# A change to a kernel

A Trainium2 kernel in raw Bass. Each change is traced through the code before it is run; then its result is given, and at the end why.

## The inputs

From the reference program:

~~~python
D_MODEL = 1024
BATCH = 1
SEQ = 256
DEPTH = 1
GLA_HEADS = 4
GLA_DK = 128
GLA_DV = 256
GLA_RANK = 16
GLA_TAU = 16.0
GLA_CHUNK = 64
GLA_QK = GLA_HEADS * GLA_DK
GLA_V = GLA_HEADS * GLA_DV
SGU_GROUPS = 8
SGU_CH = D_MODEL // SGU_GROUPS
SGU_W = SGU_GROUPS * SGU_CH
SGU_CHUNK = 128
PEER_HEADS = 8
PEER_NKEYS = 128
PEER_NEXP = PEER_NKEYS * PEER_NKEYS
PEER_DQ = 256
PEER_TOPK = 16
PEER_BLOCK = 128
EPS = 1e-6
IN_SIZES = (GLA_QK, GLA_QK, GLA_V, GLA_V, GLA_RANK, SGU_W, SGU_W, D_MODEL, D_MODEL)
IN_WIDTH = sum(IN_SIZES)
IN_SPLITS = [int(s) for s in np.cumsum(IN_SIZES)[:-1]]
DEPTH_2 = 2
GRID_W = 64
CTX_LEN = 256
ROPE_THETA = 10000.0
Q_BLOCK = 128
MLA_HEADS = 4
MLA_Q_RANK = 256
MLA_KV_RANK = 128
MLA_NOPE = 64
MLA_ROPE = 32
MLA_V = 64
DIFF_HEADS = 4
DIFF_QK = 32
DIFF_V = 2 * DIFF_QK
GQA_HEADS = 8
GQA_KV_HEADS = 2
GQA_DIM = 64
GQA_GROUP = GQA_HEADS // GQA_KV_HEADS
MIX_WIDTH = MLA_HEADS * MLA_V + DIFF_HEADS * DIFF_V + GQA_HEADS * GQA_DIM
def setup_inputs(seed=0):
    out = dict(first_inputs(seed))
    for name, value in second_inputs(seed + 1).items():
        if name != "x":
            out[name + "_2"] = value
    return out
def setup_inputs(seed=0):
    import zlib
    import numpy as np
    out = dict(_drawn_inputs(seed))
    spreads = {}
    factors = {'b_ada': 4.124,
     'norm1_w': 8.0,
     'w_alpha_up': 2.741,
     'b_alpha': 8.0,
     'gla_norm_w': 8.0,
     'sgu_ln_w': 8.0,
     'sgu_ln_b': 8.0,
     'sgu_b': 8.0,
     'norm2_w': 8.0,
     'peer_w_q': 8.0,
     'peer_keys1': 8.0,
     'peer_keys2': 8.0,
     'peer_down': 8.0,
     'peer_up': 8.0,
     'final_norm_w': 2.899,
     'g_attn_pre_2': 2.919,
     'g_mla_q_2': 8.0,
     'g_mla_kv_2': 6.572,
     'lambda_q2_2': 4.18,
     'lambda_k2_2': 7.059,
     'g_diff_sub_2': 24.616,
     'g_gqa_q_2': 8.0,
     'g_gqa_k_2': 8.0,
     'g_ffn_post_2': 2.893,
     'g_attn_post_2': 4.615,
     'lambda_q1_2': 8.0,
     'lambda_k1_2': 8.0}
    for name, (base, spread) in spreads.items():
        noise = np.random.default_rng([zlib.crc32(name.encode()), seed]).standard_normal(out[name].shape)
        drawn = base * np.exp(spread * noise) if base else spread * noise
        out[name] = __import__('jax').numpy.asarray(drawn.astype(out[name].dtype))
    for name, factor in factors.items():
        out[name] = (out[name] * factor).astype(out[name].dtype)
    return out
~~~

## The kernel

This version passes the check below. Parts that the changes do not touch are left out, as marked.

~~~python
import itertools
from contextlib import ExitStack
import numpy as np
import concourse.bass as bass
from concourse import mybir
ALU = mybir.AluOpType
ACT = mybir.ActivationFunctionType
AX = mybir.AxisListType
F32 = mybir.dt.float32
F32R = mybir.dt.float32r
U32 = mybir.dt.uint32
P = 128
# ... lines 13 to 18 left out
NSPL = 3
# ... lines 20 to 35 left out
for _name, _w in [("ident", 128), ("iota", 128), ("cosS", 32), ("sinS", 32), ("cosL", 64), ("sinL", 64), ("half", 20)]:
# ... lines 37 to 56 left out
    def at(self, *key):
        return self.known.get(key, ("start", 1)) if self.counting else self.known[key]
class Engine:
    def __init__(self, e, name, points):
        self.e, self.name, self.points = e, name, points
        self.stage, self.own, self.passed = "start", None, {}
    def wait_ge(self, *at):
        for p in at:
            if p is not None and self.passed.get(p[0], 0) < p[1]:
                self.passed[p[0]] = p[1]
                self.e.wait_ge(self.points.sem(p[0]), p[1])
# ... lines 68 to 191 left out
def make_plan():
# ... lines 193 to 195 left out
    last = ada_steps(l1, range(48))
# ... lines 197 to 276 left out
    side = weave(ffn_steps(0, 1), last[:24])
    plan += weave(out0[1:2] + out0[4:] + pre_steps(0, 0), side[:-14]) + side[-14:] + [("mods", 1, "a")]
    kv1 = qkv_steps(1, 1, False)
    ffn = weave(ffn_steps(0, 0)[:-3], last[24:]) + [("mods", 1, "f")]
# ... lines 281 to 293 left out
    return plan + out_steps(1, 0) + pre_steps(1, 0) + ffn_steps(1, 0) + [("done",)]
# ... lines 295 to 299 left out
ORDER, CHUNKS = [], {}
# ... lines 301 to 304 left out
IS_SPLIT = [k[0] not in ("ada", "ada2") for k in ORDER]
SPLITS = [n for n in range(len(ORDER)) if IS_SPLIT[n]]
SPLIT_NO = {n: k for k, n in enumerate(SPLITS)}
PASSED = list(itertools.accumulate(IS_SPLIT))
def lead(n):
    return min(SPLITS[min(PASSED[n] - 1 + LEAD, len(SPLITS) - 1)], n + NRAW) + 1 if PASSED[n] else n + LEAD + 1
def program(nc, dram, out_d, xs_d, as_d, vec_d, T):
    with ExitStack() as st:
# ... lines 313 to 318 left out
        SPL = sb("SPL", NSPL * 2048, F32R)
# ... lines 320 to 339 left out
        def source(key):
# ... lines 341 to 343 left out
            lo, hi = key[-1]
            return a[:, lo:hi]
        def width(n):
            return ORDER[n][-1][1] - ORDER[n][-1][0]
        def raw(n):
            return RAW[:, (n % NRAW) * 1024:(n % NRAW) * 1024 + width(n)]
        def split(n):
            z = (SPLIT_NO[n] % NSPL) * 2048
            return SPL[:, z:z + width(n)], SPL[:, z + 1024:z + 1024 + width(n)]
# ... lines 353 to 402 left out
        S = [room(1024) for _ in range(3)]
# ... lines 404 to 455 left out
        for l, s in ((0, 0), (0, 1), (1, 0), (1, 1)):
# ... lines 457 to 465 left out
            if (l, s) != (1, 1):
                q["QM3"], q["QD3"], q["QG3"] = q_views(l, s)
                W = 256 if s else 512
                for name, a, end in ROWS[(l, s)]:
# ... lines 470 to 474 left out
                    assert a <= end
# ... lines 476 to 486 left out
        def turned(l, s, n, i):
            q = QS[(l, s)]
            c = slice(i * P, (i + 1) * P)
# ... lines 490 to 509 left out
        def score_in(l, s, n):
            kind, h, i, u = UNITS[n]
            q, kv, c = QS[(l, s)], kv_of(l, s), slice(i * P, (i + 1) * P)
            if kind == 0:
                return q["QM3"][0:96, h, c], [v[0][0:96, h] for v in kv]
            if kind == 1:
                d = 2 * h + u
                r = slice(32 * (d % 4), 32 * (d % 4) + 32)
                return q["QD3"][r, d // 4, c], [v[1][r, d // 4] for v in kv]
            r = slice(64 * (h % 2), 64 * (h % 2) + 64)
# ... lines 520 to 565 left out
        def sync_program(e):
            sp = Engine(e, "sp", T)
            for n, key in enumerate(ORDER):
                if n >= NRAW:
                    if IS_SPLIT[n - NRAW]:
                        sp.wait_ge(T.at("hi", n - NRAW), T.at("lo", n - NRAW))
                    else:
                        sp.wait_ge(T.at("times", n - NRAW))
                e.dma_start(raw(n), source(key)).then_inc(*T.up(f"raw{n % NRAW}", 16, [("raw", n)]))
# ... lines 575 to 580 left out
        def gpsimd_program(e):
# ... lines 582 to 584 left out
            def power(out, a, n, *key):
                pool.wait_ge(T.at("rs_a", *key))
                e.tensor_tensor(out, a, con["half"][:, 0:n], ALU.pow).then_inc(*pool.up(("rs_p",) + key))
# ... lines 588 to 595 left out
            def sil2(l):
                if l == 0:
                    pool.wait_ge(T.at("full", ("g", 63)), T.at("kept", NA - 3), T.at("hl", ("peer", NA - 2)),
                                 T.at("hl", ("peer", NA - 1)))
# ... lines 600 to 646 left out
                pool.wait_ge(T.at("full", ("av", l, s, 5)) if k == "a" else T.at("scaled", ("op", l, s, 3)))
                row_of((l, s, k), QS[(l, s)]["gB"])
            def mod_rows(l, s):
                pool.wait_ge(T.at("full", ("av", l, 0, 5)))
                for n in ("A", "B"):
                    row_of((l, s, "f", n), NORM[(l, s, "f")][n + "r"])
            def c_in():
                pool.wait_ge(T.at("mul", ("peer", 99)), T.at("saved"))
                row_of("peer", gB2)
                load("x3", R[:, 0:2048], xs_d[:, :])
                load("xc", LX[1], dram["ctx"].rearrange("b (i p) d -> p (b i) d", p=P))
                load("srow", srow, dram["rows"][4096:4736].partition_broadcast(P))
                load("fn", fn, dram["rows"][3072:4096].partition_broadcast(P))
            def nT(t, i, k):
                if (i, k) == (1, 1) and t[2:] == ("a",):
                    l, s = t[:2]
                    q = QS[(l, s)]
                    pool.wait_ge(T.at("hT", t, 1), T.at("full", ("nT", t, 1, 1)))
                    load(f"wkvb{l}{s}", q["wkvb"], dram["wkvb"][l])
                    if q["wqb"] is not None:
                        load(f"wqb{l}{s}", q["wqb"], dram["wqb"][l])
            def scl(l, s, n):
                off = 56 if n == "k" else 62
                power(stat(off + 2, 2, s), stat(off, 2, s), 2, "scl", l, s, n)
            def gn_a(l, s):
                n = 2 * (10 - QS[(l, s)]["n0"])
                power(stat(88, n, s), stat(68, n, s), n, "gn", l, s)
            def an_a(l, s, k):
                power(stat(10, 2, s), stat(8, 2, s), 2, "an", l, s, k)
            def df_a(l, s):
                power(stat(144, 8, s), stat(136, 8, s), 8, "diff", l, s)
            steps = {"vt": turn_rows, "gB": gB, "AB": mod_rows, "sil": sil, "sil2": sil2, "norm_a": norm, "norm_k": norm, "mix_in": mix_in, "AT": at_, "ln": ln, "on": on,
                     "top_in": top_in, "c_in": c_in, "nT": nT, "scl": scl, "gn_a": gn_a,
                     "an_a": an_a, "df_a": df_a}
            for step in PLAN:
                pool.stage = STAGE.get(step[0], "layer")
                if step[0] in steps:
                    steps[step[0]](*step[1:])
        @block.scalar
        def scalar_program(e):
            act = Engine(e, "act", T)
            def A(out, in_, func, *points, bias=0.0, scale=1.0, accum=None):
                if accum is None:
                    ins = e.activation(out, in_, func, bias=bias, scale=scale)
                else:
                    ins = e.activation(out, in_, func, bias=bias, scale=scale, accum_out=accum)
                ins.then_inc(*act.up(*points))
            def split_hi(n):
                act.stage = "ring"
# ... lines 696 to 703 stand in the diff
                    A(junk, x3[:, i, :], ACT.Square, *(points if i else ()), accum=ss[:, i:i + 1])
            def spread(key, dst):
                act.wait_ge(T.at("full", key))
                A(dst, ps(*key), ACT.Copy, ("out", key), key)
            def turn_hi(key, Hs, i, k):
                act.wait_ge(T.at("full", key))
                A(Hs[0][:, 4 * k:4 * k + 4, i * P:(i + 1) * P], v2(ps(*key), 4), ACT.Copy, ("turned",) + key)
            def sil_():
                e.dma_start(crow, dram["rows"][4736:5760].partition_broadcast(P)).then_inc(*T.up("d_crow", 16, [("crow_in",)]))
                e.dma_start(cols[:, :], dram["cols"][:, :]).then_inc(*T.up("d_cols", 16, [("cols",)]))
                e.dma_start(cons[:, :], dram["cons"][:, :]).then_inc(*T.up("d_cons", 16, [("cons",)]))
                act.wait_ge(T.at("crow_in"))
                A(crow, crow, ACT.Silu, ("crow",))
            def sil3(l):
                act.wait_ge(T.at(f"crow2_{l}"))
                A(crow2, crow2, ACT.Silu, ("crow2", l))
            def norm_a(t):
                n = NORM[t]
                if t == "h2":
                    return
                act.wait_ge({"h1": T.at("x"), "fin": T.at("x2", 3), (0, 0, "a"): T.at("fin")}.get(t, T.at("xc")))
                junk = yb if n["ht"] is None else n["ht"][:, 0:1024]
                squares(n["x3"], ss_of(t)[0], junk, ("ss", t))
            def nT(t, i, k):
                n = NORM[t]
                if t in ROWNORM:
                    turn_hi(("nT", t, i, k), H[n["s"]], i, k)
                    return
                ht3, Hs = v2(n["ht"], 8), H[n["s"]]
                c = slice(i * P, (i + 1) * P)
                if k == 0:
                    key = ("nT", t, i, 0)
                    act.wait_ge(T.at("full", key), {"h1": T.at("A1"), "h2": T.at("A2")}.get(t) or T.at("mods", t[0], t[2]))
                    for m in range(4):
                        A(ht3[:, m, c], ps(*key)[:, m * P:(m + 1) * P], ACT.Identity, ("out", key),
                          scale=n["A"][:, m:m + 1], bias=n["B"][:, m:m + 1])
                else:
                    act.wait_ge(T.at("nT1", t, i), act.own)
                    A(Hs[0][:, :, c], ht3[:, :, c], ACT.Copy, ("hH", t, i))
            def mix_in():
                act.wait_ge(T.at("walr"))
                A(walr2[0], walr, ACT.Copy, ("walr_hi",))
            def qk(j):
                act.wait_ge(T.at("full", ("qk", j)))
                dst = (qT if j < 2 else kT)[:, (j % 2) * 512:(j % 2) * 512 + 512]
                A(dst, ps("qk", j), ACT.Copy, ("out", ("qk", j)))
            def decay(n):
                if n == 0:
# ... lines 752 to 777 left out
            def ktT_(i):
                act.wait_ge(T.at("full", ("ktT", i)))
                A(ktT[:, i * 512:(i + 1) * 512], ps("ktT", i), ACT.Copy, ("out", ("ktT", i)))
            def at_(i):
                act.wait_ge(T.at("full", ("AT", i)))
                A(AT[:, i * 512:(i + 1) * 512], ps("AT", i), ACT.Copy, ("out", ("AT", i)), ("AT", i))
# ... lines 784 to 800 left out
            def wq(h):
# ... lines 802 to 804 left out
                A(qh[h % 2], ps("wq", h), ACT.Copy, ("out", ("wq", h)))
            def sc(h):
                act.wait_ge(T.at("full", ("sc", h)))
                A(SC[:, h * 512:(h + 1) * 512], ps("sc", h), ACT.Copy, ("out", ("sc", h)))
# ... lines 809 to 813 left out
            def selT(i):
                key = ("selT", i)
                act.wait_ge(T.at("full", key))
                A(TMP[:, 2048:2816].rearrange("p (n t) -> p n t", n=3)[:, :, i * P:(i + 1) * P],
                  v2(ps(*key)[:, 0:384], 3), ACT.Copy, ("out", key), key)
            def g(n):
# ... lines 820 to 825 left out
                four = slice(4 * t4, 4 * t4 + 4)
                A(G3[0][:, :, four], src[:, 0:NE, :], ACT.Copy)
                A(G3[1][:, :, four], src[:, NE:P, :], ACT.Copy, ("out", key), ("G", t4))
            def hidden_hi(key):
                n = hidden[key]
                act.wait_ge(T.at("mul", key))
                if n >= 3:
                    act.wait_ge(T.at("second", hids[n - 3]))
                A(hid(key)[0], hid_act(key), ACT.Copy, ("hh", key))
            def hidden_free(key):
                n, slots = hidden[key], 4 if key[0] == "peer" else 3
                if n >= slots:
                    act.wait_ge(T.at("hl", hids[n - slots]))
# ... lines 839 to 861 left out
            def turn_rows(l):
                key, n = ("vt", l), turned_mod[l].shape[1]
                act.wait_ge(T.at("full", key))
                A(vec_at[l][0:n, :], ps(*key)[0:n, 0:P], ACT.Copy, ("out", key))
# ... lines 866 to 868 left out
                A(TMP[0:m, 2688:2816], ps(*key)[0:m, P:2 * P], ACT.Copy, ("out", key))
# ... lines 870 to 873 left out
            def pj(l, s, j):
# ... lines 875 to 877 left out
                if j == 7:
                    A(q["PM3"][:, :, 256:416], v2(ps(*key)[:, 0:320], 2), ACT.Copy, ("out", key))
                elif j == 0:
                    A(q["PM3"][:, :, 0:256], p2, ACT.Copy, ("out", key))
                elif j in (4, 5):
                    if (l, s) != (1, 1):
                        act.wait_ge(T.at("full", ("tr", l, s, "pd", 1)))
                    A(q["PG3"][:, :, (j - 4) * 256:(j - 3) * 256], p2, ACT.Copy, ("out", key))
                elif j == 6:
                    A(q["PG3"][:, :, 512:640], p2[:, :, 0:128], ACT.Copy)
                    A(q["VV3"][:, :, 512:640], p2[:, :, 128:256], ACT.Copy, ("out", key))
                elif j == 3:
                    A(q["VV3"][:, :, 256:512], p2, ACT.Copy, ("out", key))
                else:
                    if (l, s) == (1, 1):
                        act.wait_ge(T.at("kk", l, s))
                    A(q["PD3"][:, :, (j - 1) * 256:j * 256], p2, ACT.Copy, ("out", key))
# ... lines 895 to 908 left out
            def lr2(l, s, n, i):
                if n == "q":
                    key = ("lr2", l, s, n, i)
                    act.wait_ge(T.at("full", key), T.at("full", ("tr", l, s, "ka", 1)))
                    A(QS[(l, s)]["KA"][:, i * 384:(i + 1) * 384], ps(*key)[:, 0:384], ACT.Copy, ("out", key))
            def tr_(l, s, n, i):
# ... lines 915 to 917 left out
                for d, f, c, scale in dst:
                    A(d, v2(ps(*key)[0:rows, f * P:(f + c) * P], c), ACT.Copy, ("out", key), scale=scale)
# ... lines 920 to 927 left out
            def at(l, s, n):
                key, W = ("at", l, s, n), 256 if s else 512
                g, i = head_of(n), UNITS[n][2]
                act.wait_ge(T.at("full", key))
                if g >= 2:
                    act.wait_ge(T.at("pv", l, s, g - 2))
                A(weights_t(l, s, g)[:, :, i * P:(i + 1) * P], v2(ps(*key)[:, 0:W], W // P), ACT.Copy, ("out", key))
            def ao(l, s, p):
                key = ("av", l, s, p)
                act.wait_ge(T.at("full", key))
                A(H[s][0][:, block_of(p), :], ps(*key)[:, 0:256], ACT.Copy, ("turned",) + key)
            def ad(l, s, p):
                key = ("av", l, s, p)
                act.wait_ge(T.at("full", key))
                A(v2(QS[(l, s)]["Yf"], 2)[:, p + 2, :], ps(*key)[:, 0:256], ACT.Copy, ("out", key))
            def dT(l, s):
                key = ("dT", l, s)
                act.wait_ge(T.at("full", key))
                A(H[s][0][:, 2:4, :], v2(ps(*key), 2), ACT.Copy, ("turned",) + key)
# ... lines 947 to 963 left out
            def fs(l, s, j):
                key = (l, s, j)
                act.wait_ge(T.at("full", ("fs", l, s, j)))
                hidden_free(key)
                A(hid_act(key), ps("fs", l, s, j)[:, 0:256], ACT.Silu, ("silu",) + key)
            def fz(l, s, j):
                hidden_hi((l, s, j))
            def fo(l, s):
                for c in range(4):
                    key = ("fy", l, s, c)
                    act.wait_ge(T.at("full", key))
                    A(QS[(l, s)]["junk"][:, 512 * c:512 * c + 512], ps(*key), ACT.Square,
                      ("squared", key), ("an_s", l, s, "f"), accum=stat(40 + 4 * (c // 2) + c % 2, 1, s))
            steps = {"sil": sil_, "sil3": sil3, "norm_a": norm_a, "nT": nT, "mix_in": mix_in, "qk": qk, "decay": decay,
                     "v": project("v", vt, ACT.Copy), "sv": project("sv", sv, ACT.Gelu), "su": project("su", su, ACT.Gelu),
                     "r": gate_("r", ACT.Silu), "ga": gate_("ga", ACT.Sigmoid), "gb": gate_("gb", ACT.Sigmoid),
                     "ktT": ktT_, "AT": at_, "ln": ln, "o": o_, "gB1": gB1_, "mT": mT, "wq": wq, "sc": sc, "pick": pick,
                     "selT": selT, "g": g, "pe": pe_, "pl": pl, "ph": ph, "fz": fz, "pd": pd, "vt": turn_rows, "lam": lam, "pj": pj, "scl": scl, "lr1": lr1,
                     "lr2": lr2, "tr": tr_, "as": as_, "at": at, "ao": ao, "ad": ad, "dT": dT, "op": op, "x1": wout,
                     "an_b": an_b, "fs": fs, "fo": fo}
            done = 0
            def prepare(chunks, done):
                upto = min(max([done] + [lead(n) for n in chunks]), len(ORDER))
                for n in range(done, upto):
                    if IS_SPLIT[n]:
                        split_hi(n)
                return upto
            for step in PLAN:
                done = prepare(CHUNKS[step], done)
                act.stage = STAGE.get(step[0], "layer")
                if step[0] in steps:
                    steps[step[0]](*step[1:])
        @block.vector
        def vector_program(e):
            dve = Engine(e, "dve", T)
            def tt(out, a, b, op, *points):
                e.tensor_tensor(out, a, b, op).then_inc(*dve.up(*points))
            def ts(out, a, s1, s2, op0, op1, *points):
                if op1 is None:
                    e.tensor_scalar(out, a, s1, None, op0).then_inc(*dve.up(*points))
                else:
                    e.tensor_scalar(out, a, s1, s2, op0, op1).then_inc(*dve.up(*points))
            def stt(out, a, s, b, op0, op1, *points):
                e.scalar_tensor_tensor(out=out, in0=a, scalar=s, in1=b, op0=op0, op1=op1).then_inc(*dve.up(*points))
            def cp(out, a, *points):
                e.tensor_copy(out, a).then_inc(*dve.up(*points))
            def rsum(out, a, op, *points):
                e.tensor_reduce(out, a, AX.X, op).then_inc(*dve.up(*points))
# ... lines 1012 to 1019 stand in the diff
                row, sums = modulation(n)
                dve.wait_ge(T.at(*row), T.at("raw", n))
                for k, (c, total) in enumerate(sums):
                    last = k == len(sums) - 1
                    if not last:
                        dve.wait_ge(T.at("spare", doubles[-1]) if doubles else None)
                        doubles.append(n)
                    e.tensor_tensor_reduce(out=raw(n) if last else spare[n in in_ext], in0=raw(n), in1=c, scale=1.0, scalar=0.0,
                                           op0=ALU.mult, op1=ALU.add, accum_out=total).then_inc(*dve.up(("times" if last else "spare", n)))
            def mean_eps(ss, width, *key):
                ts(ss, ss, 1.0 / width, EPS, ALU.mult, ALU.add, ("rs_a",) + key)
            def newton(r, y, a, *key):
                dve.wait_ge(T.at("rs_p", *key))
                tt(y, r, r, ALU.mult)
                dve.wait_ge(dve.own)
                stt(y, y, -0.5, a, ALU.mult, ALU.mult)
                dve.wait_ge(dve.own)
                stt(r, y, 1.5, r, ALU.add, ALU.mult)
                dve.wait_ge(dve.own)
            def turn_lo(key, Hs, i, k, *points):
                c = slice(i * P, (i + 1) * P)
                dve.wait_ge(T.at("turned", *key))
                tt(Hs[1][:, 4 * k:4 * k + 4, c], v2(ps(*key), 4), Hs[0][:, 4 * k:4 * k + 4, c].bitcast(F32),
                   ALU.subtract, ("out", key), *points)
            def turning(x4, cs, sn, n, half, tmp):
                c = v2(cs, 2).unsqueeze(2).to_broadcast([P, 2, n, half])
                s = v2(sn, 2).unsqueeze(2).to_broadcast([P, 2, n, half])
                a4 = tmp[:, 0:2 * n * half].rearrange("p (i n d) -> p i n d", i=2, n=n)
                b4 = tmp[:, 640:640 + 2 * n * half].rearrange("p (i n d) -> p i n d", i=2, n=n)
                return c, s, a4, b4, x4[:, :, :, 0:half], x4[:, :, :, half:2 * half]
            def rope_a(*args):
                c, s, a4, b4, x1, x2 = turning(*args)
                dve.wait_ge(dve.own)
                tt(a4, x1, s, ALU.mult)
                tt(b4, x2, s, ALU.mult)
                dve.wait_ge(dve.own)
                tt(x1, x1, c, ALU.mult)
            def rope_b(x4, cs, sn, n, half, tmp, *points):
                c, s, a4, b4, x1, x2 = turning(x4, cs, sn, n, half, tmp)
                dve.wait_ge(dve.own)
                tt(x1, x1, b4, ALU.subtract)
                tt(x2, x2, c, ALU.mult)
                dve.wait_ge(dve.own)
                tt(x2, x2, a4, ALU.add, *points)
            def rope(x4, cs, sn, n, half, tmp, *points):
                rope_a(x4, cs, sn, n, half, tmp)
                rope_b(x4, cs, sn, n, half, tmp, *points)
            def top16(lists):
                first, dropped, second = [], [], []
# ... lines 1069 to 1077 left out
                for (vals, vo, io, work), at in zip(lists, dropped):
                    dve.wait_ge(at)
                    e.max(vo[:, 8:16], work).then_inc(*dve.up())
                    second.append(dve.own)
                for (vals, vo, io, work), at in zip(lists, second):
# ... lines 1083 to 1094 left out
            def mods_(l, part):
                bias = col["b_ada2b" if l else "b_ada2a"]
                blocks = slice(0, 16) if part == "a" else slice(16, 48)
# ... lines 1098 to 1141 left out
            def nT(t, i, k):
# ... lines 1143 to 1149 left out
                c = slice(i * P, (i + 1) * P)
                dve.wait_ge(T.at("full", key), {"h1": T.at("A1"), "h2": T.at("A2")}.get(t) or T.at("mods", t[0], t[2]))
                for m in range(4):
                    ts(ht3[:, 4 + m, c], ps(*key)[:, m * P:(m + 1) * P], n["A"][:, 4 + m:5 + m], n["B"][:, 4 + m:5 + m],
                       ALU.mult, ALU.add, ("nT1", t, i), ("out", key))
                if i == 1:
                    for n in range(2):
                        c = slice(n * P, (n + 1) * P)
                        dve.wait_ge(T.at("hH", t, n), dve.own)
                        tt(Hs[1][:, :, c], ht3[:, :, c], Hs[0][:, :, c].bitcast(F32), ALU.subtract, ("hT", t, n))
            def mix_in():
                dve.wait_ge(T.at("walr_hi"))
                tt(walr2[1], walr, walr2[0].bitcast(F32), ALU.subtract, ("walr_lo",))
# ... lines 1163 to 1173 left out
            def decay(n):
# ... lines 1175 to 1180 left out
                elif n == 2:
                    dve.wait_ge(T.at("dec_e", 1))
                    stt(la, z, 0.0, eA, ALU.min, ALU.subtract)
                    dve.wait_ge(dve.own, T.at("msk"))
                    for h in range(4):
                        s = slice(h * 256, (h + 1) * 256)
                        e.tensor_tensor_scan(Gc[:, s], msk, la[:, s], 0.0, ALU.mult, ALU.add).then_inc(*dve.up(("G",)))
                elif n == 3:
                    dve.wait_ge(dve.own)
                    tt(la.rearrange("p (c t) -> p c t", t=64), G16[:, :, 63:64].to_broadcast([P, 16, 64]), G16,
                       ALU.subtract, ("dG",))
# ... lines 1192 to 1239 left out
            def on():
# ... lines 1241 to 1245 left out
                for n in range(8):
                    s = slice(n * 256, (n + 1) * 256)
                    hs = slice((n % 4) * 256, (n % 4) * 256 + 256)
# ... lines 1249 to 1269 left out
            def wout(j):
                key, cs = ("wout", j), slice(j * 256, (j + 1) * 256)
# ... lines 1272 to 1276 left out
            def t16(h, half):
                s = SC[:, h * 512:(h + 1) * 512]
                dve.wait_ge(T.at("out", ("sc", h)))
                top16([(s[:, n * P:(n + 1) * P], V5[:, n // 2, n % 2, h, :], I5[:, n // 2, n % 2, h, :],
                        SC2[:, n * P:(n + 1) * P]) for n in range(2 * half, 2 * half + 2)])
# ... lines 1282 to 1295 left out
            def pick(i, q):
# ... lines 1297 to 1300 left out
                if q < 2:
# ... lines 1302 to 1310 left out
                    if s == 0:
                        tv3 = v2(t["tv"], 8)
                        tt(gt3, tv3, tv3[:, :, 0:1].to_broadcast([P, 8, 16]), ALU.subtract, ("gt0", i))
# ... lines 1314 to 1326 left out
            def oh_(n):
# ... lines 1328 to 1330 left out
                for m in range(2):
                    s, t = (n % 3) * 512 + m * P, slice(2 * n + m, 2 * n + m + 1)
                    ts(TMP[:, s:s + P], iota, i1T[:, t], gateT[:, t], ALU.is_equal, ALU.mult)
                    ts(TMP[:, s + 256:s + 256 + P], iota, i2T[:, t], None, ALU.is_equal, None, ("one", n))
            def hidden_lo(key):
                hi, lo = hid(key)
                dve.wait_ge(T.at("hh", key))
                tt(lo, hid_act(key), hi.bitcast(F32), ALU.subtract, ("hl", key))
# ... lines 1339 to 1345 left out
            def lam():
# ... lines 1347 to 1353 left out
                for l in range(2):
                    e2, lm, g = stat(18 + 4 * l, 2, 1), lamc[:, l:l + 1], srow[:, 320 * l:320 * l + 64]
                    dve.wait_ge(T.at("lam1", l))
                    tt(lm, e2[:, 1:2], e2[:, 0:1], ALU.subtract)
                    dve.wait_ge(dve.own)
                    ts(lm, lm, LAM_INIT[l], None, ALU.subtract, None)
                    ts(g, g, 1.0 - LAM_INIT[l], None, ALU.mult, None, ("lam",))
            def peer_out():
                for c in range(4):
                    i, h = c // 2, c % 2
                    s, key = slice(h * 512, (h + 1) * 512), ("py", c)
# ... lines 1365 to 1458 left out
            def ao(l, s, p):
                key = ("av", l, s, p)
                dve.wait_ge(T.at("turned", *key))
                tt(H[s][1][:, block_of(p), :], ps(*key)[:, 0:256], H[s][0][:, block_of(p), :].bitcast(F32), ALU.subtract,
# ... lines 1463 to 1484 left out
            def dT(l, s):
                key = ("dT", l, s)
                dve.wait_ge(T.at("turned", *key))
                tt(H[s][1][:, 2:4, :], v2(ps(*key), 2), H[s][0][:, 2:4, :].bitcast(F32), ALU.subtract, ("out", key))
# ... lines 1489 to 1491 left out
            def scale(l, s, j):
                key, c = ("op", l, s, j), slice(j * 256, (j + 1) * 256)
# ... lines 1494 to 1519 left out
            def fo(l, s, last=False):
                for c in (3,) if last else range(3):
                    key, h = ("fy", l, s, c), slice(512 * (c % 2), 512 * (c % 2) + 512)
# ... lines 1523 to 1526 left out
                     "on": on, "sgu": sgu, "r": gate_("r", o), "ga": gate_("ga", o), "gb": gate_("gb", su),
                     "merge": merge, "mT": mT, "x1": wout, "t16": t16, "IF": if_, "cand": cand, "top2": top2,
                     "pick": pick, "oh": oh_, "pm": pm, "ph": ph, "fz": fz, "lam": lam, "peer_out": peer_out, "scl": scl, "lr2": lr2,
                     "kpe": kpe, "gn_a": gn_a, "gn_b": gn_b, "gn_c": gn_c, "gn_d": gn_d, "qpe": qpe, "rd": rd, "as": as_, "nm": nm, "ao": ao, "df_a": df_a, "df_b": df_b, "dT": dT, "op": op,
                     "an_a": an_a, "an_b": an_b, "fs": fs, "fo": fo}
            done = 0
            def prepare(chunks, done):
                upto = min(max([done] + [lead(n) for n in chunks]), len(ORDER))
                for n in range(done, upto):
                    if IS_SPLIT[n]:
                        split_lo(n)
                    else:
                        times_c(n)
                return upto
            for step in PLAN:
                now = CHUNKS[step]
                if step[0] == "ada" and now[0] < SPLITS[0]:
                    now = [min(now[0], SPLITS[0] - LEAD - 1)]
                if step[0] == "pe":
                    now = CHUNKS[("pe", step[1], 0)] if step[2] == 2 else []
                done = prepare(now, done)
                dve.stage = STAGE.get(step[0], "layer")
                if step[0] in steps:
                    steps[step[0]](*step[1:])
        @block.tensor
        def tensor_program(e):
            pe = Engine(e, "pe", T)
            held, turn = {}, {}
            def take(key, rotation):
                n = turn.get(rotation, 0)
                turn[rotation] = n + 1
                b = rotation[n % len(rotation)]
                if b in held:
                    pe.wait_ge(*([T.at("squared", held[b]), T.at("scaled", held[b])] if held[b][0] == "fy" else
                                 [T.at("out", held[b])]))
                held[b], T.bank[key] = key, b
                return bk[b][:, :]
            def mm(out, lhsT, rhs, start, stop, *points):
                ins = e.matmul(out, lhsT, rhs, start=start, stop=stop, skip_group_check=True)
                if points:
                    ins.then_inc(*pe.up(*points))
            def warm(b, *step):
                for _ in range(WARM.get(step, 0)):
                    mm(b, ident, cons[:, 0:256], True, True)
            def blocks(b, srcs, rows, *points):
                for n, a in enumerate(srcs):
                    ins = e.transpose(b[0:rows, n * P:(n + 1) * P], a, ident)
                    if n == len(srcs) - 1:
                        ins.then_inc(*pe.up(*points))
# ... lines 1576 to 1599 stand in the diff
                pe.wait_ge(*points)
                for k in range(4):
                    c = 4 * key[-1] + k
                    mm(b[:, k * P:(k + 1) * P], gcol[:, c:c + 1].to_broadcast([P, P]), ident, True, True,
                       *((("full", key),) if k == 3 else ()))
            def columns(key, src, rotation, *points):
                b = take(key, rotation)
                warm(b[:, 0:256], *key)
                pe.wait_ge(*points)
                k0 = 4 * key[-1]
                blocks(b, [src[:, (k0 + k) * P:(k0 + k + 1) * P] for k in range(4)], P, ("full", key))
            MIX, GATE, EARLY = (0, 1, 2, 3, 4, 5), (2, 3, 4, 5), (6, 7)
            PROJ = {(0, 1): (6, 7), (0, 0): (5, 7), (1, 0): (4, 7), (1, 1): (6, 7)}
            SCORE = {(0, 1): (0, 1, 2), (0, 0): (0, 1, 2, 3, 4), (1, 0): (0, 1, 2, 3, 5)}
            VALUE = {(0, 1): (3, 4), (0, 0): (6, 7), (1, 0): (6, 7)}
            REST = {(0, 1): (0, 1, 2), (0, 0): (6, 7), (1, 0): (5, 6, 7)}
            def nT(t, i, k):
                pe.wait_ge(T.at("cons"))
                if t == "h1" and (i, k) == (0, 0):
                    pe.wait_ge(T.at("times", 9))
                if t in ("h1", "h2"):
                    rotation = MIX
                elif t == (1, 0, "a"):
                    rotation = (0, 1, 2, 3)
                elif t == (0, 0, "a"):
                    rotation = (5, 6, 7)
                else:
                    rotation = (PROJ if t[2] == "a" else REST)[t[:2]]
                columns(("nT", t, i, k), v2(NORM[t]["xn"], 2)[:, i, :], rotation, T.at("xn", t, i))
            def alr():
                b = take(("alr",), MIX)
                warm(b[:, 0:256], "alr")
                pe.wait_ge(T.at("walr_lo"), T.at("hT", "h1", 1))
                for k in range(8):
                    for q, (x, y) in enumerate(pairs([w[:, 16 * k:16 * k + 16] for w in walr2], [h[:, k, :] for h in H[0]])):
                        last = k == 7 and q == 2
                        mm(b[0:16, 0:256], x, y, k == 0 and q == 0, last, *((("full", ("alr",)),) if last else ()))
            def qk(j):
                b = take(("qk", j), MIX)
                for n, m in enumerate(CHUNKS[("qk", j)]):
                    feat(m, b[:, n * 256:(n + 1) * 256], H[0], *((("full", ("qk", j)),) if n == 1 else ()))
            def z_():
                pe.wait_ge(T.at("wau"), T.at("out", ("alr",)))
                for j in range(2):
                    b = take(("z", j), MIX)
                    for i in range(2):
                        h = 2 * j + i
                        mm(b[:, i * 256:i * 256 + 256], wau[0:16, h * P:(h + 1) * P], alrT[0:16, :], True, True,
                           *((("full", ("z", j)),) if i == 1 else ()))
# ... lines 1649 to 1657 left out
            def at_(i):
                b = take(("AT", i), MIX)
                pe.wait_ge(T.at("qd"))
                for h in range(4):
                    s = slice(h * 256 + i * P, h * 256 + (i + 1) * P)
                    mm(b[:, h * P:(h + 1) * P], ki[:, s], qd[:, s], True, True,
                       *((("full", ("AT", i)),) if h == 3 else ()))
            def S_(c, j):
                b = take(("S", c, j), MIX)
                rows = slice(64 * (c % 2), 64 * (c % 2) + 64)
                pe.wait_ge(T.at("out", ("ktT", c // 2)), T.at("out", ("v", 3)))
                for i in range(2):
                    h = 2 * j + i
                    mm(b[:, i * 256:(i + 1) * 256], ktT4[rows, c // 2, h, :], vt3[rows, c // 2, h * 256:(h + 1) * 256],
                       True, True, *((("full", ("S", c, j)),) if i == 1 else ()))
            def o_(i, j):
# ... lines 1674 to 1676 left out
                for m in range(2):
                    h = 2 * j + m
                    oc = slice(m * 256, (m + 1) * 256)
                    mm(b[:, oc], AT[:, i * 512 + h * P:i * 512 + (h + 1) * P], vt3[:, i, h * 256:(h + 1) * 256], True, False)
                    for c in (2 * i, 2 * i + 1):
                        if c == 0:
                            continue
                        r = slice(64 * (c % 2), 64 * (c % 2) + 64)
                        mm(b[r, oc], qd[:, h * 256 + c * 64:h * 256 + c * 64 + 64], S[c - 1][:, h * 256:(h + 1) * 256],
                           False, c % 2 == 1, *((("full", key),) if c % 2 == 1 and m == 1 else ()))
            def sgu(i, j):
                key = ("sgu", i, j)
                b = take(key, MIX)
                pe.wait_ge(T.at("sgw0"), T.at("ln2"))
                for m in range(4):
                    g = 4 * j + m
                    mm(b[:, m * P:(m + 1) * P], sgw[:, g * P:(g + 1) * P], sv3[:, i, g * P:(g + 1) * P], True, True,
                       *((("full", key),) if m == 3 else ()))
            def gB1_(h):
                spread(("gB1", h), MOD[:, 16:24], MIX, T.at("A2"))
            def mT(i, k):
                columns(("mT", i, k), v2(o, 2)[:, i, :], MIX, T.at("m", 2 * k + 1))
            def wout(j, c):
                b = take(("wout", j), MIX) if c == 0 else ps("wout", j)
                pe.wait_ge(T.at("out", ("mT", 1, c)))
                tok(("wout", j), b, MT, 256, {c: CHUNKS[("wo", j, c)][0]})
            def wq(h):
                b = take(("wq", h), MIX)
                warm(b[:, 0:256], "wq", h)
                pe.wait_ge(T.at("hT", "h2", 1))
                for n, m in enumerate(CHUNKS[("wq", h)]):
                    feat(m, b[:, n * 256:(n + 1) * 256], H[0], *((("full", ("wq", h)),) if n == 1 else ()))
            def sc(h):
                key, q = ("sc", h), qh[h % 2]
                b = take(key, MIX)
                pe.wait_ge(T.at("out", ("wq", h)), T.at("keys"))
                for i in range(2):
                    for s in range(2):
                        mm(b[:, (i * 2 + s) * P:(i * 2 + s + 1) * P], q[:, s * 256 + i * P:s * 256 + (i + 1) * P],
                           keys[:, s * P:(s + 1) * P], True, True, *((("full", key),) if i == 1 and s == 1 else ()))
            def selT(i):
                key, t = ("selT", i), TOP[i]
                b = take(key, MIX)
                warm(b[:, 0:256], *key)
                pe.wait_ge(T.at("pick", i))
                blocks(b, [t["gt"], t["side"][0]["res"], t["side"][1]["res"]], P, ("full", key))
            def g(n):
                key = ("g", n // 2)
                b = ps(*key) if n % 2 else take(key, GATE)
                o1 = v2(TMP[:, (n % 3) * 512:(n % 3) * 512 + 256], 2)
                o2 = v2(TMP[:, (n % 3) * 512 + 256:(n % 3) * 512 + 512], 2)
                pe.wait_ge(T.at("one", n))
                for m in range(2):
                    q = 2 * (n % 2) + m
                    done = [("ohs", n)] + [("full", key)] * (n % 2)
# ... lines 1732 to 1746 stand in the diff
                feat(CHUNKS[("pe", j, 0)][0], b[:, 0:256], H[0], ("full", ("pe", j)), ks=range(2 * q, 2 * q + 2))
            def pd(j):
                b = take(("pd", j), (4, 5))
                feat(CHUNKS[("pd", j)][0], b[:, 0:256], H[0], ("full", ("pd", j)))
            def pu(j):
                if j == SEQ[0]:
                    for c in range(4):
                        take(("py", c), (c,))
                second_product(("peer", j), CHUNKS[("pu", j)][0], [ps("py", c) for c in range(4)], j == SEQ[0], j == P - 1,
                               ("py",))
            def turn_rows(l):
                b = take(("vt", l), MIX if l == "peer" else PROJ[(l, 0)])
                if l == "peer":
                    pe.wait_ge(T.at("A2"))
                    e.transpose(b[0:8, 0:P], turned_mod[l], ident).then_inc(*pe.up(("full", ("vt", l))))
                    return
                pe.wait_ge(T.at("mods", l, "f"))
                e.transpose(b[0:turned_mod[l].shape[1], 0:P], turned_mod[l], ident)
                e.transpose(b[0:turned_ab[l].shape[1], P:2 * P], turned_ab[l], ident).then_inc(*pe.up(("full", ("vt", l))))
            def pj(l, s, j):
                key = ("pj", l, s, j)
                b = take(key, PROJ[(l, s)])
                warm(b[:, 0:256], *key)
                pe.wait_ge(T.at("hT", (l, s, "a"), 1))
                tok(key, b, H[s], 160 if j == 7 else 256)
            def lr1(l, s, n):
                kc, src3 = low(l, s, n)[:2]
                key, w = ("lr1", l, s, n), kc * P
                b = take(key, PROJ[(l, s)])
                pe.wait_ge(T.at("scl", l, s, n))
                for i in range(2):
                    src = QS[(l, s)]["aT"][:, 512 + i * w:512 + (i + 1) * w] if n == "k" else src3[:, i, :]
                    for k in range(kc):
                        ins = e.transpose(b[:, k * 256 + i * P:k * 256 + (i + 1) * P], src[:, k * P:(k + 1) * P], ident)
                        if i == 1 and k == kc - 1:
                            ins.then_inc(*pe.up(("full", key)))
            def lr2(l, s, n, i):
                kc, _, _, wb, w = low(l, s, n)
                key = ("lr2", l, s, n, i)
                aT3 = v2(QS[(l, s)]["aT"][:, 0:kc * 256], kc)
                b = take(key, PROJ[(l, s)])
                warm(b[:, 0:256], *key)
                pe.wait_ge(T.at("out", ("lr1", l, s, n)), T.at(("wkvb" if n == "k" else "wqb") + f"{l}{s}"))
                for k in range(kc):
                    mm(b[:, 0:w], aT3[:, k, i * P:(i + 1) * P], v2(wb, kc)[:, k, :], k == 0, k == kc - 1,
                       *((("full", key),) if k == kc - 1 else ()))
            def tr_(l, s, n, i):
                key = ("tr", l, s, n, i)
# ... lines 1795 to 1799 left out
            def as_(l, s, n):
# ... lines 1801 to 1808 left out
                last = 0 if s else 1
                for k in range(last + 1):
                    for b, m in zip(banks, units):
                        qa, ks = score_in(l, s, m)
                        mm(b[:, k * 256:(k + 1) * 256], qa, ks[k], True, True, *((("full", ("as", l, s, m)),) if k == last else ()))
            def at(l, s, n):
                key = ("at", l, s, n)
                b = take(key, SCORE[(l, s)])
                warm(b[:, 0:256], *key)
                pe.wait_ge(T.at("nm", l, s, n))
                blocks(b, [row(l, s, n)[:, k * P:(k + 1) * P] for k in range(2 if s else 4)], P, ("full", key))
            def av(l, s, g):
                vals, pt, last = value_in(l, s, g), weights_t(l, s, g), 1 if s else 3
# ... lines 1822 to 1828 left out
                r = slice(64 * (g % 2), 64 * (g % 2) + 64)
                for k, v in enumerate(vals):
                    done = [("pv", l, s, g)] + [("full", key)] * (g % 2)
                    mm(b[r, 0:256], v, pt[:, k, :], k == 0, k == last, *(done if k == last else ()))
# ... lines 1833 to 1869 left out
def constants():
# ... lines 1871 to 1882 left out
    c[:, CONS["half"][0]:CONS["half"][0] + 20] = -0.5
# ... lines 1884 to 1950 left out
    points = Points()
    make(points)
    points.counting = False
# ... lines 1954 to 1956 left out
~~~

## The check

Each version is built for the chip and then run in the instruction-level simulator with its race detector on. The run must end, and the outputs must be finite and agree with the reference within bounds. A version can fail by a data race, a semaphore race, a deadlock, NaN or inf, wrong values, a read of memory that it has not written, or a refusal by the build. The simulator fills memory that was never written with NaN and refuses most reads of bytes that still belong to an earlier tile. The race detector takes semaphore waits and drains, with what follows from them, as order. Queue order serves between TensorE's matmuls and transposes, except in the row-tile case below; on another engine it does not order a compute instruction's write after an earlier compute instruction's read, whatever the distance. It also counts as data races, when nothing orders them, two engines on one PSUM bank and 32-partition quadrant, reads included; two matmuls from different row tiles of one tiling mode into one bank and quadrant; and two Pool instructions in which different Q7 cores both read or both write the same 16 partitions, the cores being counted from each operand's start partition. A wait on an engine's compute instruction covers its earlier compute instructions. Most reads of SBUF or PSUM bytes last written under another tensor's name are refused, padding included.

## Change 1, to the kernel above

~~~diff
--- before.py
+++ after.py
@@ -696,8 +696,12 @@
                 act.wait_ge(T.at("raw", n))
                 k = SPLIT_NO[n]
                 if k >= NSPL:
+                    act.wait_ge(T.at("used0", SPLITS[k - NSPL]))
+                w = width(n) // 2
+                A(split(n)[0][:, 0:w], raw(n)[:, 0:w], ACT.Copy, ("hi0", n))
+                if k >= NSPL:
                     act.wait_ge(T.at("used", SPLITS[k - NSPL]))
-                A(split(n)[0], raw(n), ACT.Copy, ("hi", n))
+                A(split(n)[0][:, w:2 * w], raw(n)[:, w:2 * w], ACT.Copy, ("hi", n))
             def squares(x3, ss, junk, *points):
                 for i in range(2):
                     act.wait_ge(act.own)
@@ -1012,8 +1016,11 @@
             def split_lo(n):
                 hi, lo = split(n)
                 dve.stage = "ring"
-                dve.wait_ge(T.at("hi", n))
-                tt(lo, raw(n), hi.bitcast(F32), ALU.subtract, ("lo", n))
+                w = width(n) // 2
+                for half in range(2):
+                    c = slice(half * w, (half + 1) * w)
+                    dve.wait_ge(T.at("hi" if half else "hi0", n))
+                    tt(lo[:, c], raw(n)[:, c], hi[:, c].bitcast(F32), ALU.subtract, ("lo" if half else "lo0", n))
             doubles = []
             def times_c(n):
                 dve.stage = "ring"
@@ -1576,24 +1583,25 @@
             def tok(key, b, Hs, n, chunks=None):
                 for c, m in (chunks or dict(enumerate(CHUNKS[key]))).items():
                     hi, lo = split(m)
-                    pe.wait_ge(T.at("hi", m), T.at("lo", m))
                     w = (v2(hi, 4), v2(lo, 4))
-                    for i in range(2):
-                        for k in range(4):
+                    for half in range(2):
+                        pe.wait_ge(*[T.at(p + "0" * (half == 0), m) for p in ("hi", "lo")])
+                        for i, k in [(i, 2 * half + k) for i in range(2) for k in range(2)]:
                             hs = [h[:, 4 * c + k, i * P:(i + 1) * P] for h in Hs]
                             for q, (x, y) in enumerate(pairs(hs, [v[:, k, :] for v in w])):
-                                last = i == 1 and k == 3 and q == 2
-                                done = [("used", m)] + [("full", key)] * (c == 1)
+                                last = i == 1 and k in (1, 3) and q == 2
+                                done = [("used" if half else "used0", m)] + [("full", key)] * (c == 1 and half == 1)
                                 mm(b[:, i * n:(i + 1) * n], x, y, c == 0 and i == 0 and k == 0 and q == 0,
                                    c == 1 and k == 3 and q == 2, *(done if last else ()))
             def feat(m, out, Hs, *points, ks=range(8)):
                 hi, lo = split(m)
-                pe.wait_ge(T.at("hi", m), T.at("lo", m))
                 w = (v2(hi, 8), v2(lo, 8))
                 for k in ks:
+                    pe.wait_ge(*[T.at(n + "0" * (k < 4), m) for n in ("hi", "lo")])
                     for q, (x, y) in enumerate(pairs([v[:, k, :] for v in w], [h[:, k, :] for h in Hs])):
-                        last = k == 7 and q == 2
-                        mm(out, x, y, k == 0 and q == 0, last, *((("used", m),) + points if last else ()))
+                        last, half = k == 7 and q == 2, k == 3 and q == 2
+                        mm(out, x, y, k == 0 and q == 0, last,
+                           *((("used", m),) + points if last else (("used0", m),) if half else ()))
             def spread(key, gcol, rotation, *points):
                 b = take(key, rotation)
                 warm(b[:, 0:256], *key)
@@ -1732,15 +1740,16 @@
                     mm(b[:, q * P:(q + 1) * P], o1[:, m, :], o2[:, m, :], True, True, *(done if m == 1 else ()))
             def second_product(key, m, banks, first, last, whole):
                 hi, lo = split(m)
-                pe.wait_ge(T.at("hh", key), T.at("hl", key), T.at("hi", m), T.at("lo", m))
+                pe.wait_ge(T.at("hh", key), T.at("hl", key))
                 for i in range(2):
                     for h in range(2):
+                        pe.wait_ge(*[T.at(n + "0" * (h == 0), m) for n in ("hi", "lo")])
                         xs = [x[:, i * P:(i + 1) * P] for x in hid(key)]
                         ys = [y[:, h * 512:(h + 1) * 512] for y in (hi, lo)]
                         for q, (x, y) in enumerate(pairs(xs, ys)):
                             end = i == 1 and h == 1 and q == 2
                             points = [("full", whole + (2 * i + h,))] * (last and q == 2)
-                            points += [("used", m), ("second", key)] * end
+                            points += [("used", m), ("second", key)] * end + [("used0", m)] * (i == 1 and h == 0 and q == 2)
                             mm(banks[2 * i + h], x, y, first and q == 0, last and q == 2, *points)
             def pe_(j, q):
                 b = take(("pe", j), EARLY) if q == 0 else ps("pe", j)
~~~

### Trace

1. The hunks in order.
 - `split_hi`: one ACT copy per chunk becomes two, columns `0:w` and `w:2*w` with `w = width(n) // 2`. The points are `hi0` and `hi`, and the waits are on `used0` and `used` of the chunk three splits back.
 - `split_lo`: one DVE subtraction becomes two, after `hi0` and `hi`, posting `lo0` and `lo`.
 - `tok`: matmuls are regrouped by half of the chunk, and `used0` is posted after the first half.
 - `feat`: waits move into the k loop, and `used0` is posted at k == 3.
 - `second_product`: waits are per column half, and `used0` is posted at i=1, h=0.
 - Memory touched: the three `SPL` slots (2048 columns each: hi at z, lo at z+1024), the `RAW` ring and the output banks.

2. RAW ring. Could `e.dma_start(raw(n), ...)` overwrite bytes still being read? SP waits for `("hi", n - NRAW)` and `("lo", n - NRAW)`. Each is now the second of two compute instructions on its engine, and a wait on a compute instruction covers that engine's earlier compute instructions. The reads of `raw(n)[:, 0:w]` are covered. Closed.

3. `tok`, order and flags, chunk c=0. Half 0 runs (i,k) = (0,0),(0,1),(1,0),(1,1). Half 1 runs (0,2),(0,3),(1,2),(1,3). The start flag is true only at c=0, i=0, k=0, q=0. It clears the written bits of the whole 2 KiB bank in the touched quadrants, as the Trainium skill's PSUM page states for `first_mm`. The i=1 columns `n:2n` are first written at (1,0) with clear bits, so they are overwritten; later ones add. Interleaving i does not disturb this, because no second start occurs. `last` holds at (1,1) q=2, which posts `used0`, and at (1,3) q=2, which posts `used`. With c=1, half=1 it also posts `full`. The values are sound.

4. `tok`, which bytes. `v2(hi, 4)` gives four blocks of width/4. Blocks 0 and 1 are exactly the columns `0:width/2`, which `hi0`/`lo0` wrote. For width 1024 that is 0:512; for width 640 it is 0:320. Reads after writes are right within one chunk.

5. `feat`. `v2(hi, 8)` at width 1024 has blocks of 128, and k<4 is 0:512. The waits select `hi0`/`lo0` for k 0..3 and `hi`/`lo` for k 4..7. `used0` is posted at k=3, q=2. For `pe_` with `ks=range(2 * q, 2 * q + 2)`, q=1 runs k=2,3 and posts it; q=3 runs k=6,7 and posts `used`. Closed.

6. `second_product`. i=0: h=0 reads 0:512 after `hi0`/`lo0`, and h=1 reads 512:1024 after `hi`/`lo`. i=1: h=0 reads 0:512 for the last time and posts `used0` at q=2; h=1 posts `used`. The last reader of the first half is indeed the one that posts. Closed.

7. Cycles. ACT's `hi0(k)` waits for `used0(k-3)`, which comes no later than `used(k-3)`, waited for before. PE waits for `hi0`/`lo0` before `hi`/`lo`, all of which it waited for together before. Each new wait is met no later than the old one in the same place, so no new cycle arises. Any consumer of a split in the left-out lines that did not go through `tok`, `feat` or `second_product` would lack `used0`; those lines are not printed.

8. Slot reuse with equal widths. Chunk m and chunk m+3 (in split numbers) share a slot. With both 1024 wide, `hi0(m+3)` writes 0:512 after `used0(m)`, when PE has finished with 0:512 of hi and lo. DVE's read of hi 0:512 for `lo0(m)` preceded PE's matmuls through the wait on `lo0`. DVE's `lo0(m+3)` waits for `hi0(m+3)` and inherits this. Closed for equal widths.

9. Are widths equal? `width(n)` is `ORDER[n][-1][1] - ORDER[n][-1][0]`, per chunk. In `pj`, `tok(key, b, H[s], 160 if j == 7 else 256)` writes `b[:, i * n:(i + 1) * n]` with n=160, so each `v[:, k, :]` has 160 columns and the chunk is 4*160 = 640 wide. `p2`-style evacuation for j==7 also takes `[:, 0:320]`, two tokens blocks of 160. Other projections are 1024 wide.
 Take m as the first chunk of a `pj` with j=7. Its halves are 0:320 and 320:640. `used0(m)` is posted when PE has read only 0:320. Chunk m+3, of width 1024, has w=512, and `A(split(n)[0][:, 0:w], ...)` writes hi 0:512. Columns 320:512 belong to m's second half, which PE still reads at k=2 (320:480) and k=3 (480:640). The only slot wait before that write is on `used0(m)`. `lo0(m+3)` has the same overlap in lo.

10. Is there another order? The ACT copy for m+3 is issued by `prepare` before a step. `CHUNKS[("pj", l, s, 7)]` holds m and m+1, so `lead(m+1)` prepares up to split m+1+LEAD, unless the NRAW bound is smaller. With LEAD of 2 or more, m+3 is prepared before ACT's `pj` step waits for `full` of this key, and nothing else stands between. The value of LEAD is in left-out lines; with LEAD 1 the copy could come after `full`. Three slots are worth having only if the engines run ahead, and the old guard on `used` was written for that, so 2 or more is the likely value. DVE's `prepare` uses the same lead.

11. Could m+3 also be 640 wide? The j=7 chunks come two to a step, so the chunk three later belongs to another step, most likely a 1024-wide one. The ordering lines are partly left out, but j=7 projections occur for several (l, s), each a chance for this.

12. The reverse case: m is 1024 wide and m+3 is 640 wide. `hi0` writes 0:320 inside the released 0:512, and `hi` writes 320:640 after `used(m)`. No fault.

13. Weighing. Arithmetic, flags, raw ring and waits all close. The one fault is the half boundary at 320 in a narrow chunk against 512 in its successor: ACT and DVE write columns 320:512 that TensorE has not been shown to have finished reading. Between engines the race detector takes only semaphore waits and drains, with what follows from them, as order, so the forecast is a data race on `SPL`, met before any wrong value is compared. The remaining doubt is LEAD and the chunk order.

Verdict before the run: it fails with a data race (chance of passing: 10 in 100).

### Result

The version failed with a data race.

~~~text
RaceCondition: Single-core race (core 0)
WRITE(SPL) without proper synchronization with prior op READ(SPL) which is DVE instruction #2181, but this WRITE is only synchronized with DVE instructions through #2180.
Prior Instruction I-10907 : DVE TensorTensor wait:S[act_ring]>=686 out=[dt.float32r@SPL_set+1344:[[6144, 128], [1, 320]]] in=[dt.float32@RAW_set+2368:[[4096, 128], [1, 320]], dt.float32@SPL_set+320:[[6144, 128], [1, 320]]] op=AluOpType.subtract  update:S[dve_ring]++1
Current Instruction I-5127 : ACT Activation wait:S[pe_layer]>=16 out=[dt.float32r@SPL_set:[[6144, 128], [1, 512]]] in=[dt.float32@RAW_set+1024:[[4096, 128], [1, 512]], 0, 1, 0] func=ActivationFunctionType.Copy  update:S[act_ring]++1
~~~

## Trying a fix

Step 9: DVE instruction #2181 reads `SPL` 320:640, a 640-wide chunk's second half, while ACT writes 0:512; its `S[pe_layer]>=16` covers DVE through #2180. The early release must depend on both widths; `split_hi` decides this for ACT, and DVE's `lo0` inherits it.

~~~diff
--- before.py
+++ after.py
@@ -697,5 +697,6 @@
                 k = SPLIT_NO[n]
                 if k >= NSPL:
-                    act.wait_ge(T.at("used0", SPLITS[k - NSPL]))
+                    old = SPLITS[k - NSPL]
+                    act.wait_ge(T.at("used0" if width(n) <= width(old) else "used", old))
                 w = width(n) // 2
                 A(split(n)[0][:, 0:w], raw(n)[:, 0:w], ACT.Copy, ("hi0", n))
~~~

A chunk wider than the slot's former one now waits for `used`, after every TensorE read and, through `lo`, after DVE #2181. Equal or narrower chunks keep `used0`, whose released half contains their first half. The stronger wait is the one the passing kernel had, so a new deadlock is unlikely. What remains is a second race hidden behind this one, such as a reader of a split in left-out lines. Chance of passing: 88 in 100.

The patched version passed the check.

The patched version passed in the simulator and was not run on a chip. The patch cures the fault: every 512-column write behind a 640-wide chunk now waits for `used`. Given up is the early release for a wider successor. Its first copy needs that wait, since the old block k=3 reaches from 480 to 640. Equal and narrower successors keep `used0`. The printed lines show no other place to mend.

## Why change 1 failed

A slot is released by halves of the old chunk and refilled by halves of the new one, so `used0` is enough only where the old half contains the new. Before the change, the single ACT copy waited for `used`, which TensorE posts after waiting on `lo` and after its own last read.

That semaphore order is needed between engines comes from the check. The Trainium skill's architecture page calls unsynced concurrent access a real hazard: on a chip DVE or PE could take the successor's columns.

The trace in hindsight. The forecast was right, and step 9 decided it. Steps 9 and 13 set the ACT write against TensorE's second-half reads. The reported pair is DVE's own read of the second half of hi for `lo`, which the same missing wait leaves unordered and which the trace did not list. Steps 10 and 11 rested on a guessed LEAD and chunk order. The result settles one place: a 512-column write follows a 640-wide chunk in the slot without sufficient order. The TensorE overlap of step 9 and the matching overlap in lo were not reported, and the patched version has neither, since `used` guards them too.

To carry over. When a ring slot is released and refilled in parts, compute the part boundaries for the old and the new occupant separately, for every pair of widths that can follow each other in a slot, and check all readers of the unreleased part, the producer's helper engine included.
